# A change to a kernel

A Trainium2 kernel in raw Bass. Each change is traced through the code before it is run; then its result is given, and at the end why.

## The inputs

From the reference program:

~~~python
D_MODEL = 1024
BATCH = 1
SEQ = 512
DEPTH = 1
ATT_HEADS = 8
ATT_HEAD_DIM = 64
IDX_HEADS = 8
IDX_HEAD_DIM = 64
TOPK_MAX = 256
Q_BLOCK = 128
RET_HEADS = 4
RET_HEAD_DIM = 128
RET_CHUNK = 128
ROPE_THETA = 10000.0
ATT_WIDTH = ATT_HEADS * ATT_HEAD_DIM
RET_WIDTH = RET_HEADS * RET_HEAD_DIM
MIX_WIDTH = ATT_WIDTH + RET_WIDTH
IN_SPLITS = (ATT_WIDTH, ATT_WIDTH, ATT_WIDTH, IDX_HEADS * IDX_HEAD_DIM, IDX_HEAD_DIM, IDX_HEADS,
             RET_WIDTH, RET_WIDTH, RET_WIDTH, RET_WIDTH)
IN_WIDTH = sum(IN_SPLITS)
N_GROUPS = 4
EXPERTS_PER_GROUP = 8
N_EXPERTS = N_GROUPS * EXPERTS_PER_GROUP
EXPERT_TOPK = 2
D_EXPERT = 256
N_MOD = 6
EPS = 1e-6
kernel_name = 'hybrid_dsa_retention_hmoe_block'
_drawn_inputs = setup_inputs
def setup_inputs(seed: int = 0) -> dict:
    key = jax.random.key(seed)
    ks = jax.random.split(key, 20)
    f32 = jnp.float32
    nrm = lambda k, shape, s: jax.random.normal(k, shape, f32) * s
    L = DEPTH
    x = jax.random.normal(ks[0], (BATCH, SEQ, D_MODEL), f32)
    c = jax.random.normal(ks[1], (BATCH, D_MODEL), f32)
    positions = (jax.random.randint(ks[2], (BATCH, 1), 0, 1024) + jnp.arange(SEQ)[None, :]).astype(jnp.int32)
    return {
        'x': x,
        'c': c,
        'positions': positions,
        'g_pre_mix': 1.0 + nrm(ks[3], (L, D_MODEL), 0.05),
        'w_ada': nrm(ks[4], (L, D_MODEL, N_MOD * D_MODEL), 0.5 * D_MODEL ** -0.5),
        'b_ada': nrm(ks[5], (L, N_MOD * D_MODEL), 0.02),
        'w_in': nrm(ks[6], (L, D_MODEL, IN_WIDTH), D_MODEL ** -0.5),
        'w_out': nrm(ks[7], (L, MIX_WIDTH, D_MODEL), MIX_WIDTH ** -0.5),
        'g_post_mix': 1.0 + nrm(ks[8], (L, D_MODEL), 0.05),
        'g_pre_ffn': 1.0 + nrm(ks[9], (L, D_MODEL), 0.05),
        'w_group': nrm(ks[10], (L, D_MODEL, N_GROUPS), D_MODEL ** -0.5),
        'b_group': nrm(ks[11], (L, N_GROUPS), 0.01),
        'w_expert': nrm(ks[12], (L, D_MODEL, N_EXPERTS), D_MODEL ** -0.5),
        'b_expert': nrm(ks[13], (L, N_EXPERTS), 0.01),
        'w_gate_exp': nrm(ks[14], (L, N_EXPERTS, D_MODEL, D_EXPERT), D_MODEL ** -0.5),
        'w_up_exp': nrm(ks[15], (L, N_EXPERTS, D_MODEL, D_EXPERT), D_MODEL ** -0.5),
        'w_down_exp': nrm(ks[16], (L, N_EXPERTS, D_EXPERT, D_MODEL), D_EXPERT ** -0.5),
        'g_post_ffn': 1.0 + nrm(ks[17], (L, D_MODEL), 0.05),
    }
def setup_inputs(seed=0):
    import zlib
    import numpy as np
    out = dict(_drawn_inputs(seed))
    spreads = {}
    factors = {'b_group': 3.057, 'b_expert': 2.802, 'g_post_ffn': 3.832}
    for name, (base, spread) in spreads.items():
        noise = np.random.default_rng([zlib.crc32(name.encode()), seed]).standard_normal(out[name].shape)
        drawn = base * np.exp(spread * noise) if base else spread * noise
        out[name] = __import__('jax').numpy.asarray(drawn.astype(out[name].dtype))
    for name, factor in factors.items():
        out[name] = (out[name] * factor).astype(out[name].dtype)
    return out
~~~

## The kernel

This version passes the check below. Parts that the changes do not touch are left out, as marked.

~~~python
from contextlib import ExitStack
import math
import numpy as np
import concourse.bass as bass
from concourse import mybir
P = 128
D = 1024
S = 512
NB = S // P
KD = D // P
HEADS, DH = 8, 64
RHEADS, RDH = 4, 128
TOPK = min(256, S // 4)
NG, EPG = 4, 8
# ... lines 15 to 22 left out
MAGIC = 1.5 * 2.0 ** 23
TWO_PI = (6.28125, 0.0019350051879882812, 3.019916050268e-07)
# ... lines 25 to 30 left out
UNIT_OF = {p: u for u, places in enumerate(UNITS) for p in places}
NT = NU + NOV
NOBODY = 8 * S
RING = 4
# ... lines 35 to 37 left out
ACT = mybir.ActivationFunctionType
AX = mybir.AxisListType.X
F32 = mybir.dt.float32
I32 = mybir.dt.int32
U32 = mybir.dt.uint32
# ... lines 43 to 55 stand in the diff
C_EPS = C_KEY + NE
C_ZERO = C_EPS + 1
NCONST = C_ZERO + 1
def shape_constants():
    c = np.zeros((P, NCONST), np.float32)
# ... lines 61 to 65 left out
    c[:, C_FREQ:C_FREQ + 64] = np.float32(10000.0) ** (-np.arange(64, dtype=np.float32) / np.float32(64))
# ... lines 67 to 78 left out
class Plan:
    def __init__(self):
        self.bank, self.before, last = {}, {}, {}
        self.tp, self.sc, self.rope, self.unit, self.scores = {}, {}, {}, {}, 0
        self.v = {}
        def use(name, bank, width=1):
            self.bank[name] = bank
            self.before[name] = [last[b] for b in range(bank, bank + width) if b in last]
            for b in range(bank, bank + width):
                last[b] = name
        def turn(name):
            self.tp[name] = len(self.tp)
            use(name, 2 + self.tp[name] % 2)
# ... lines 92 to 95 left out
            self.scores += 1
        def step(*name):
            self.steps.append(name)
        self.steps = []
        waiting = None
# ... lines 101 to 107 stand in the diff
            name = ("unit", s, b)
            self.unit[name] = n
            use(name, n % 2)
            step(*name)
            if waiting:
# ... lines 113 to 118 left out
            if s in ("vr", "va"):
# ... lines 120 to 143 left out
            if s in ("ka", "va", "kr") and b == NB - 1:
                m = {"ka": 2, "va": 3, "kr": 4}[s]
# ... lines 146 to 177 left out
def build(nc, t, out):
    plan = Plan()
    steps = plan.steps
    with ExitStack() as ctx:
        def sb(name, words, dt=F32, parts=P):
            return ctx.enter_context(nc.sbuf_tensor(name, [parts, words], dt))
        def sem(name):
            return ctx.enter_context(nc.semaphore(name))
# ... lines 186 to 193 left out
        accB = sb("accB", D)
# ... lines 195 to 198 left out
        cst = sb("cst", NCONST)
        cosT = sb("cosT", NB * 64)
        sinT = sb("sinT", NB * 64)
        sm = sb("sm", 256)
        rb = sb("rb", 36)
        posi = sb("posi", NB, I32)
# ... lines 205 to 210 left out
        hT3 = hT[:, :].rearrange("p (k t) -> p k t", k=KD)
        ident = cst[:, C_ID:C_ID + P]
        ones = cst[:, C_ONES:C_ONES + P]
        qaT = work[:, 0:2048].rearrange("p (c t) -> p c t", c=4)
        kaT = work[:, 2048:4096].rearrange("p (c t) -> p c t", c=4)
        va = work[:, 4096:6144].rearrange("p (b e) -> p b e", b=NB)
# ... lines 217 to 219 left out
        xn = work[:, 0:4096].rearrange("p (b d) -> p b d", b=NB)
# ... lines 221 to 227 left out
        vr = tail(2).rearrange("p (b e) -> p b e", b=NB)
        gr = tail(3).rearrange("p (b e) -> p b e", b=NB)
        def chunk(n, cols=512):
            s = n % RING
            return ring[:, s * SLOT:s * SLOT + KD * cols].rearrange("p (k n) -> p k n", k=KD)
# ... lines 233 to 240 left out
        cc, sc_, cg, cb = cols(0, 8), cols(8, 8), cols(16, 8), cols(24, 16)
        gs1, sh1 = cols(40, 8), cols(48, 8)
        ss1, r1 = cols(56, 4), cols(60, 4)
        posf = cols(64, 4)
# ... lines 245 to 251 left out
        modA_s = cols(222, 16)
        yss, yr = cols(238, 4), cols(242, 4)
        top8 = cols(248, 8)
        x_in, decay_in, x_again = sem("x_in"), sem("decay_in"), sem("x_again")
        cst_in, c_in, pre_in, post_in = sem("cst_in"), sem("c_in"), sem("pre_in"), sem("post_in")
        landed = [sem(f"landed{s}") for s in range(RING)]
# ... lines 258 to 263 stand in the diff
        modA_done, gs_ready = sem("modA_done"), sem("gs_ready")
        unit_done, tp_done, sc_done, o_done = sem("unit_done"), sem("tp_done"), sem("sc_done"), sem("o_done")
        rope_ab, roped = sem("rope_ab"), sem("roped")
        evac = sem("evac")
        v_ready = sem("v_ready")
# ... lines 269 to 283 left out
        xg_in = [sem(f"xg_in{i}") for i in range(RING)]
        gu_in = [sem(f"gu_in{i}") for i in range(RING)]
        down_in = [sem(f"down_in{i}") for i in range(RING)]
# ... lines 287 to 301 left out
        g2_in, accB_clear, bias_in = sem("g2_in"), sem("accB_clear"), sem("bias_in")
        y_base = sem("y_base")
        h2_dram = nc.dram_tensor("h2_rows", [S, D], F32, kind="Internal").ap()
        y_dram = nc.dram_tensor("pair_rows", [2 * S, D], F32, kind="Internal").ap()
        w_ada = t["w_ada"].rearrange("l (p k) n -> (l p) k n", k=KD)
# ... lines 307 to 315 left out
            return t[name].rearrange("l (p k) -> (l p) k", k=KD)
        def prow(ap, n):
            return ap.broadcast_to([P, n])
        block = ctx.enter_context(nc.Block())
        def bank(use):
# ... lines 321 to 328 stand in the diff
                return v_ready, plan.v[use] + 1
            if kind == "unit":
                return g_ready, use[2] + 1
            return {"modA": lambda: (gs_ready, 2),
                    "router": lambda: (lg_ready, 1),
                    "MOD": lambda: (mod_ready, 2 * (use[1] - 2) + use[2] + 1),
                    "idx": lambda: (relu_ready, IHEADS.index(use[1:]) + 1),
                    "ret": lambda: (it_ready, NB * use[1] + use[2] + 1),
                    "reto": lambda: (R_ready, use[1] + 1),
                    "att": lambda: (att_max, use[1] + 1),
                    "atto": lambda: (att_ready, use[1] + 1),
                    "wout": lambda: (mix_n, use[1] + 1)}[kind]()
        def take(pe, use):
            for earlier in plan.before[use]:
                pe.wait_ge(*read_out(earlier))
            return ps[plan.bank[use]]
        def used_up(item):
            kind, what = item
            if kind == "ada":
                return ada_done, what + 1
            if kind == "in":
# ... lines 350 to 356 stand in the diff
        EG = [work[:, 2048 + i * F:2048 + (i + 1) * F] for i in range(2)]
        HID = [work[:, 2560 + i * F:2560 + (i + 1) * F] for i in range(2)]
        HT = [work[:, 8192 + i * KF * P:8192 + (i + 1) * KF * P].rearrange("p (i c) -> p i c", i=KF) for i in range(2)]
        XT_BANK, GU_BANK, HT_BANK, Y_BANK = (2, 3), (4, 5), 1, (0, 6, 7)
        YG = [at.rearrange("p (j d) -> p j d", j=2) for at in (work[:, 4 * D:6 * D], work[:, 6 * D:8 * D],
                                                               hT[:, 0:2 * D], hT[:, 2 * D:4 * D])]
        def load_gate_up(sp, e, s, signal):
            w = KD * F
            base = s * SLOT
            sp.dma_start(ring[:, base:base + w], pick(wg_d, e)).then_inc(signal, 16)
            sp.dma_start(ring[:, base + w:base + 2 * w], pick(wu_d, e)).then_inc(signal, 16)
        def load_down(sp, e, s, signal):
            sp.dma_start(ring[:, s * SLOT + 2 * KD * F:(s + 1) * SLOT], pick(wd_d, e)).then_inc(signal, 16)
        def pick(ap, e):
            return ap[e, :, :] if isinstance(e, int) else ap[bass.ds(e, 1), :, :].rearrange("a p n -> (a p) n")
        def land(eng, n):
            extra = 16 if n == AT[("router", 0)] else 0
            eng.wait_ge(landed[n % RING], 16 * (n // RING + 1) + extra)
        def iT(h, j):
            at = (0, 512, 896, 1152)[j] + (h % 2) * 1280
            return retbuf[:, at:at + S - j * P]
        zero = cst[:, C_ZERO:C_ZERO + 1]
        eps = cst[:, C_EPS:C_EPS + 1]
        def each_overflow(eng, work_on):
            eng.wait_ge(ctl_ready, 1)
            count = eng.value_load(ctl[0:1, NOV:NOV + 1], min_val=0, max_val=NOV)
            with eng.If(count > 0):
                with eng.Fori(0, count) as o:
# ... lines 385 to 399 left out
        LG, GMAX, GSUBV, GEXV, GSUM, GTOP = rt(0, 36), rt(144, 1), rt(152, NG), rt(168, NG), rt(184, 1), rt(188, 1)
# ... lines 401 to 419 left out
        def _(sp):
            sp.dma_start(cst[:, :], t["cst"]).then_inc(cst_in, 16)
            for n, (kind, what) in enumerate(ITEMS):
                s = n % RING
# ... lines 424 to 430 stand in the diff
                elif kind == "out":
                    sp.dma_start(chunk(n), w_out[:, :, what * 512:(what + 1) * 512]).then_inc(landed[s], 16)
                else:
# ... lines 434 to 442 stand in the diff
            sp.wait_ge(it_ready, NB * RHEADS)
            sp.dma_start(x3, t["x"].rearrange("a (b p) d -> (a p) b d", p=P)).then_inc(x_again, 16)
            sp.wait_ge(ret_ready, NB)
            for e in range(RING):
                sp.wait_ge(*used_up(ITEMS[len(ITEMS) - RING + e]))
                load_gate_up(sp, e, e, gu_in[e])
                load_down(sp, e, e, down_in[e])
            sp.wait_ge(order_ready, 1)
            for u in range(UNIT_OF[RING], NU):
                named = []
                for place in UNITS[u]:
                    before = UNIT_OF[place - RING]
                    named.append(sp.value_load(ctl[0:1, NOV + 1 + place:NOV + 2 + place], min_val=0, max_val=NE - 1))
                    sp.wait_ge(gu_mm, before + 1)
                    load_gate_up(sp, named[-1], place % RING, gu_in[place % RING])
                for place, e in zip(UNITS[u], named):
                    sp.wait_ge(y_mm, 2 * UNIT_OF[place - RING] + 2)
                    load_down(sp, e, place % RING, down_in[place % RING])
            sp.wait_ge(y_mm, 2 * NU)
            def overflow(o):
                sp.wait_ge(ov_go, o + 1)
                e = sp.value_load(ctl[0:1, bass.ds(o, 1)], min_val=0, max_val=NE - 1)
                load_gate_up(sp, e, 0, ov_w)
                load_down(sp, e, 0, ov_w)
            each_overflow(sp, overflow)
            for b in range(NB):
                sp.wait_ge(o_add, b + 1)
                sp.dma_start(out_blocks[b], YG[b][:, 1, :]).then_inc(o_out, 16)
            sp.wait_ge(o_out, 16 * NB)
        @block.tensor
        def _(pe):
            def chunk_unit(name, b):
                n = AT[("in", name)]
                width = KW if name == "kw" else 512
# ... lines 477 to 486 stand in the diff
            def turn(name, b):
                use = ("turn", name, b)
                r = plan.rope[("unit", name, b)]
                o = take(pe, use)
                pe.wait_ge(roped, r + 1)
                src = ropebuf[:, 1024 + (r % 2) * 512:1536 + (r % 2) * 512]
                for c in range(1 if name == "kw" else 4):
                    mm = pe.transpose(o[:, c * P:(c + 1) * P], src[:, c * P:(c + 1) * P], ident)
                mm.then_inc(tp_done, 1)
            def sum_mod(m):
                pe.wait_ge(ada_done, 2 * m + 2)
                o = bank(("modA",))
                a = accA[:, m, :].rearrange("p (q k) -> p k q", k=KD)
                for k in range(KD):
                    mm = pe.matmul(o[:, m * KD + k:m * KD + k + 1], a[:, k, :], ones[:, 0:1], start=True, stop=True)
# ... lines 502 to 515 stand in the diff
                for n in range(2):
                    o = take(pe, ("MOD", m, n))
                    pe.matmul(o[:, :], ones, accB[:, n * 512:(n + 1) * 512], start=True, stop=True).then_inc(mod_done, 1)
            def idx(b, h):
                n = (b + 1) * P
                lo = DH * (h % 2)
                o = take(pe, ("idx", b, h))
                pe.wait_ge(*brought(("turn", "qi", b)))
                pe.matmul(o[:, 0:n], qiT[lo:lo + DH, h // 2, b * P:(b + 1) * P], kiT[lo:lo + DH, 0:n],
                          start=True, stop=True).then_inc(sc_done, 1)
            def ret_scores(h):
                if h == 0:
                    pe.wait_ge(*brought(("turn", "kr", NB - 1)))
                for j in range(NB):
                    n = S - j * P
                    o = take(pe, ("ret", h, j))
                    pe.matmul(o[:, 0:n], krT[:, h, j * P:(j + 1) * P], qrT[:, h, j * P:S], start=True,
                              stop=True).then_inc(sc_done, 1)
            def ret_values(h):
                o = take(pe, ("reto", h))
                pe.wait_ge(it_ready, NB * (h + 1))
                pe.wait_ge(v_ready, 2 * NB)
                for i in range(NB):
                    for j in range(i + 1):
                        mm = pe.matmul(o[:, i * P:(i + 1) * P], iT(h, j)[:, (i - j) * P:(i - j + 1) * P],
                                       vr[:, j, h * RDH:(h + 1) * RDH], start=(j == 0), stop=(j == i))
                mm.then_inc(o_done, 1)
            def turn_ret(b):
                o = take(pe, ("rett", b))
                pe.wait_ge(ret_ready, b + 1)
                for c in range(4):
                    mm = pe.transpose(o[:, c * P:(c + 1) * P], Rsb[:, b, c * P:(c + 1) * P], ident)
                mm.then_inc(tp_done, 1)
            def att_scores(u):
# ... lines 550 to 552 left out
                o = take(pe, ("att", u))
                pe.wait_ge(*brought(("turn", "qa", b)))
                pe.matmul(o[:, 0:n], qaT[lo:lo + DH, h // 2, b * P:(b + 1) * P], kaT[lo:lo + DH, h // 2, 0:n],
                          start=True, stop=True).then_inc(sc_done, 1)
            def att_turn(u):
                b, h = AHEADS[u]
                o = take(pe, ("pt", u))
                pe.wait_ge(att_exp, u + 1)
                for j in range(b + 1):
                    mm = pe.transpose(o[:, j * P:(j + 1) * P], PEX[u % 2][:, j * P:(j + 1) * P], ident)
                mm.then_inc(tp_done, 1)
            def att_values(u):
                b, h = AHEADS[u]
                if h == 0:
                    take(pe, ("atto", b))
                    pe.wait_ge(v_ready, b + 1)
                o = bank(("atto", b))
                pe.wait_ge(*brought(("pt", u)))
# ... lines 571 to 574 left out
            def turn_att(b):
# ... lines 576 to 579 left out
                mm.then_inc(tp_done, 1)
            def project():
                def wout(b, ks):
                    if b == 0 and ks[0] == 0:
                        pe.wait_ge(*brought(("attt", NB - 1)))
# ... lines 585 to 596 left out
                def turn_h2(b):
                    pe.wait_ge(h2_ready, b + 1)
                    for q in range(2):
# ... lines 600 to 603 left out
                        mm.then_inc(tp_done, 1)
                def route(b):
                    pe.wait_ge(*brought(("h2", b, 1)))
# ... lines 607 to 618 left out
                pe.wait_ge(*brought(("rett", NB - 1)))
# ... lines 620 to 665 left out
            def turn_x(u):
                pe.wait_ge(xg_in[u % RING], 16 * (u // RING + 1))
# ... lines 668 to 676 left out
            def gate_up(u):
                for place in UNITS[u]:
                    pe.wait_ge(gu_in[place % RING], 32 * (place // RING + 1))
# ... lines 680 to 698 left out
            def down(u):
                for place in UNITS[u]:
                    pe.wait_ge(down_in[place % RING], 16 * (place // RING + 1))
                pe.wait_ge(ht_ev, u + 1)
                r = P // len(UNITS[u])
                for n in range(2):
# ... lines 705 to 708 left out
                    for i in range(KF):
                        for h, place in enumerate(UNITS[u]):
                            rows = slice(h * r, (h + 1) * r)
                            mm = pe.matmul(o[rows, :], HT[u % 2][:, i, rows],
                                           expert(place % RING)[2][:, i, n * 512:(n + 1) * 512],
# ... lines 714 to 725 left out
            def overflow(o):
                pe.wait_ge(ov_x, o * 16 + 16)
                rows = XG[0].rearrange("p (q k) -> p k q", k=KD)
                for k in range(KD):
                    mm = pe.transpose(ps[2 + k // 4][:, (k % 4) * P:(k % 4 + 1) * P], rows[:, k, :], ident)
# ... lines 731 to 738 left out
                for i in range(KF):
                    mm = pe.transpose(ps[HT_BANK][:, i * P:(i + 1) * P], v[:, i, :], ident)
# ... lines 741 to 751 left out
        def _(act):
            a = nc.scalar
            act.dma_start(cc, t["c"].rearrange("a (p k) -> (a p) k", k=KD)).then_inc(c_in, 16)
            act.dma_start(posi[:, :], t["positions"].rearrange("a (b p) -> (a p) b", p=P),
                          allow_slow_non_contiguous=True).then_inc(c_in, 16)
            act.dma_start(cg, pcol("g_pre_mix")).then_inc(pre_in, 16)
            act.dma_start(cb.rearrange("p (m k) -> p m k", m=2),
# ... lines 759 to 767 stand in the diff
            act.wait_ge(x_ss, NB)
            a.activation(r1, ss1, ACT.Sqrt, bias=eps, scale=1.0 / D).then_inc(x_sq, 1)
            act.wait_ge(x_r, 1)
            for b in range(NB):
                a.activation(xn[:, b, :], x3[:, b, :], ACT.Identity, bias=zero, scale=ss1[:, b:b + 1]).then_inc(x_n, 1)
            def bring(use, dst):
                act.wait_ge(tp_done, plan.tp[use] + 1)
                n = dst.shape[1] if len(dst.shape) == 2 else dst.shape[1] * dst.shape[2]
                src = bank(use)[:, 0:n]
# ... lines 777 to 787 stand in the diff
            act.dma_start(rb[:, NG:NG + NE], prow(t["b_expert"], NE)).then_inc(post_in, 16)
            into = {"qi": qiT, "qr": qrT, "kr": krT, "ka": kaT, "qa": qaT}
            for s in steps:
                if s in plan.v:
                    name, b = s[1:]
                    act.wait_ge(unit_done, plan.unit[s] + 1)
                    a.activation((vr if name == "vr" else va)[:, b, :], bank(s)[:, :], ACT.Copy).then_inc(v_ready, 1)
                elif s[0] == "unit" and s[1] == "gr":
                    act.wait_ge(unit_done, plan.unit[s] + 1)
                    a.activation(gr[:, s[2], :], bank(s)[:, :], ACT.Exp, scale=-1.0).then_inc(g_exp, 1)
                elif s[0] == "turn":
                    name, b = s[1:]
                    if name == "kw":
# ... lines 801 to 803 left out
                elif s[0] == "idx":
                    b, h = s[1:]
                    i, n = IHEADS.index((b, h)), (b + 1) * P
                    act.wait_ge(sc_done, plan.sc[s] + 1)
                    if i >= 2:
                        act.wait_ge(relu_used, i - 1)
                    a.activation(RELU[i % 2][:, 0:n], bank(s)[:, 0:n], ACT.Relu).then_inc(relu_ready, 1)
                elif s[0] == "att":
# ... lines 812 to 815 left out
                    if u >= 2:
                        act.wait_ge(tp_done, plan.tp[("pt", u - 2)] + 1)
                    a.activation(PEX[u % 2][:, 0:n], SMX[u % 2][:, 0:n], ACT.Exp, bias=nmx[:, u % 2:u % 2 + 1],
                                 scale=-1.0, accum_out=rsum[:, b, h:h + 1]).then_inc(att_exp, 1)
                elif s[0] == "pt":
# ... lines 821 to 824 left out
                elif s[0] == "attt":
                    if s[1] == 0:
                        act.wait_ge(unit_done, len(plan.unit))
                    bring(s, hT3[:, 0:4, s[1] * P:(s[1] + 1) * P])
                elif s[0] == "reto":
                    h = s[1]
                    if h == 0:
                        act.wait_ge(sc_done, plan.sc[("att", NH - 1)] + 1)
                        act.dma_start(G2, prow(t["g_post_ffn"], D)).then_inc(g2_in, 16)
                    act.wait_ge(o_done, NH + h + 1)
                    a.activation(Rsb[:, :, h * RDH:(h + 1) * RDH],
                                 bank(s)[:, :].rearrange("p (b e) -> p b e", b=NB), ACT.Copy).then_inc(R_ready, 1)
                elif s[0] == "RETN":
                    act.wait_ge(ret_ss, RHEADS)
                    a.activation(rr, ssr, ACT.Sqrt, bias=eps, scale=1.0 / RDH).then_inc(ret_sq, 1)
                    for b in range(NB):
                        bring(("rett", b), hT3[:, 4:8, b * P:(b + 1) * P])
                elif s[0] == "OUT":
                    for b in range(NB + 1):
                        if b < NB:
# ... lines 845 to 848 left out
                            a.activation(rm[:, b:b + 1], ssm[:, b:b + 1], ACT.Sqrt, bias=eps,
                                         scale=1.0 / D).then_inc(mix_sq, 1)
# ... lines 851 to 855 left out
                        if b < NB:
# ... lines 857 to 859 left out
                            a.activation(r2[:, b:b + 1], ss2[:, b:b + 1], ACT.Sqrt, bias=eps,
                                         scale=1.0 / D).then_inc(res_sq, 1)
# ... lines 862 to 872 left out
            def gated(u):
# ... lines 874 to 876 left out
                a.activation(EG[u % 2], ps[GU_BANK[u % 2]][:, 0:F], ACT.Exp, scale=-1.0).then_inc(gu_exp, 1)
# ... lines 878 to 898 left out
            def overflow(o):
# ... lines 900 to 905 left out
                a.activation(EG[0], ps[4][:, 0:F], ACT.Exp, scale=-1.0).then_inc(ov_exp, 1)
# ... lines 907 to 916 left out
            for b in range(NB):
# ... lines 918 to 920 left out
                a.activation(yr[:, b:b + 1], yss[:, b:b + 1], ACT.Sqrt, bias=eps, scale=1.0 / D).then_inc(y_sq, 1)
        @block.vector
        def _(dve):
            v = nc.vector
            chained = [0]
            def link(ins):
                chained[0] += 1
                ins.then_inc(v_chain, 1)
                dve.wait_ge(v_chain, chained[0])
            def relay(ins, s, n):
                ins.then_inc(s, 1)
# ... lines 932 to 951 stand in the diff
            link(v.tensor_tensor(sc_, cc, ctmp[:, 0:8], ALU.mult))
            def ada(i, piece, pieces):
# ... lines 954 to 961 stand in the diff
                    if m < 2 and k == 0:
                        ins = v.tensor_scalar(acc, w[:, 0, :], sc_[:, 0:1], None, ALU.mult)
                    else:
                        ins = v.scalar_tensor_tensor(out=acc, in0=w[:, k, :], scalar=sc_[:, k:k + 1], in1=acc,
                                                     op0=ALU.mult, op1=ALU.add)
                    if k < KD - 1:
# ... lines 968 to 986 stand in the diff
                width = 64 if name == "kw" else 512
                heads, hd = width // d, d // 2
                dve.wait_ge(unit_done, plan.unit[s] + 1)
                if r == 0:
                    dve.wait_ge(trig_ready, 2)
                else:
                    dve.wait_ge(roped, r)
                src = bank(s)[:, 0:width].rearrange("p (h a i) -> p h a i", h=heads, a=2)
                for n, tab in enumerate((cosT, sinT)):
                    tb = tab[:, b * 64:(b + 1) * 64].rearrange("p (i e) -> p i e", e=64 // hd)[:, :, 0]
                    tb = tb.unsqueeze(1).unsqueeze(1).to_broadcast([P, heads, 2, hd])
                    dst = ropebuf[:, n * 512:n * 512 + width].rearrange("p (h a i) -> p h a i", h=heads, a=2)
                    if n == 1 and name == "kw":
                        v.tensor_scalar(wi[:, b, :], bank(s)[:, DH:KW], IDX_SCALE, None, ALU.mult)
                    ins = v.tensor_tensor(dst, src, tb, ALU.mult)
                ins.then_inc(rope_ab, 1)
            def mask_of(b):
                at = (None, 0, 256, 640)[b]
                return cst[:, C_CAUSAL:C_CAUSAL + P] if b == 0 else score[:, at:at + (b + 1) * P]
# ... lines 1006 to 1018 left out
            def first_best(x, best, marks, least, numbers, n, chosen):
                link(v.tensor_reduce(best.rearrange("p b n -> p (b n)"), x, AX, ALU.max))
                link(v.tensor_tensor(marks, x, best.to_broadcast([P, NB, n]), ALU.is_equal))
# ... lines 1022 to 1024 left out
                link(v.tensor_tensor(chosen, marks, least.to_broadcast([P, NB, n]), ALU.is_equal))
            def routing():
                def numbers(n):
                    return cst[:, C_IOTA:C_IOTA + n].unsqueeze(1).to_broadcast([P, NB, n])
# ... lines 1029 to 1031 left out
                relay(v.tensor_tensor(LG, bank(("router",))[:, 0:144].rearrange("p (b n) -> p b n", b=NB),
                                      rb[:, :].unsqueeze(1).to_broadcast([P, NB, NG + NE]), ALU.add), lg_ready, 1)
                first_best(LG[:, :, 0:NG], GMAX, GT, GM, numbers(NG), NG, SG)
                v.tensor_tensor(GSUBV, LG[:, :, 0:NG], GMAX.to_broadcast([P, NB, NG]), ALU.subtract).then_inc(g_sub, 1)
                prod = retbuf[:, 384:512].rearrange("p (b e g) -> p b e g", b=NB, e=EPG)
                for b in range(NB):
                    last = v.tensor_tensor(prod[:, b, :, :], LG[:, b, NG:].rearrange("p (g e) -> p e g", g=NG),
                                           SG[:, b, :].unsqueeze(1).to_broadcast([P, EPG, NG]), ALU.mult)
# ... lines 1040 to 1044 left out
                v.tensor_tensor(flat(DSUB), flat(EMAX2), flat(EMAX), ALU.subtract).then_inc(d_sub, 1)
                for b in range(NB):
                    for oh, o in ((OH1, O1), (OH2, O2)):
                        last = v.tensor_tensor(oh[:, b, :].rearrange("p (g e) -> p g e", g=NG),
# ... lines 1049 to 1114 left out
                v.tensor_tensor(IN_TILE, IN_TILE, cst[:, C_PAIR:C_PAIR + 2 * NB].unsqueeze(2).to_broadcast(
                    [P, 2 * NB, NT]), ALU.mult).then_inc(slot_ready, 1)
                dve.wait_ge(table_done, 1)
                o = bank(("table",))[:, 0:NT]
# ... lines 1119 to 1122 left out
            for s in steps:
                if s in plan.rope:
                    rotate(s)
                elif s in plan.v:
                    pass
                elif s[0] == "unit":
                    b = s[2]
                    dve.wait_ge(g_exp, b + 1)
                    link(v.tensor_scalar(gr[:, b, :], gr[:, b, :], 1.0, None, ALU.add))
                    link(v.reciprocal(gr[:, b, :], gr[:, b, :]))
                    relay(v.tensor_tensor(gr[:, b, :], bank(s)[:, :], gr[:, b, :], ALU.mult), g_ready, b + 1)
                elif s[0] == "idx":
                    b, h = s[1:]
                    i = IHEADS.index((b, h))
# ... lines 1137 to 1139 left out
                    if h == 0:
                        relay(v.tensor_scalar(m, r, wi[:, b, h:h + 1], None, ALU.mult), relu_used, i + 1)
                    else:
                        relay(v.scalar_tensor_tensor(out=m, in0=r, scalar=wi[:, b, h:h + 1], in1=m, op0=ALU.mult,
                                                     op1=ALU.add), relu_used, i + 1)
                    if h == HEADS - 1:
                        link(v.tensor_tensor(m[:, b * P:n], m[:, b * P:n], cst[:, C_CAUSAL:C_CAUSAL + P], ALU.add))
                elif s[0] == "att":
# ... lines 1148 to 1150 left out
                    dve.wait_ge(sc_done, plan.sc[s] + 1)
                    if u == 0:
                        dve.wait_ge(x_n, NB)
                    if u >= 2:
                        dve.wait_ge(att_exp, u - 1)
                    v.tensor_tensor_reduce(SMX[u % 2][:, 0:n], bank(s)[:, 0:n], mask_of(b),
                                           -ATT_SCALE, 3.0e38, ALU.add, ALU.min,
                                           nmx[:, u % 2:u % 2 + 1]).then_inc(att_max, 1)
                elif s[0] == "pv" and AHEADS[s[1]][1] == HEADS - 1:
# ... lines 1160 to 1162 left out
                    link(v.reciprocal(rinv, rsum[:, b, :]))
                    dve.wait_ge(o_done, u + 1)
                    v.tensor_tensor(ato[:, b, :].rearrange("p (h e) -> p h e", h=HEADS),
                                    bank(("atto", b))[:, :].rearrange("p (h e) -> p h e", h=HEADS),
                                    rinv.unsqueeze(2).to_broadcast([P, HEADS, DH]), ALU.mult).then_inc(att_ready, 1)
# ... lines 1168 to 1174 stand in the diff
                    if h == 0:
                        dve.wait_ge(decay_in, 16)
                    if h == 1:
                        dve.wait_ge(o_done, NH)
                    if h >= 2:
                        dve.wait_ge(o_done, NH + h - 1)
                    for j in range(NB):
                        n = S - j * P
                        dve.wait_ge(sc_done, plan.sc[("ret", h, j)] + 1)
                        v.tensor_tensor(iT(h, j), bank(("ret", h, j))[:, 0:n], decay[:, h, 0:n],
                                        ALU.mult).then_inc(it_ready, 1)
                elif s[0] == "reto":
                    h = s[1]
                    if h == 0:
                        dve.wait_ge(roped, len(plan.rope))
# ... lines 1190 to 1193 left out
                    relay(v.tensor_reduce(ssr[:, h * NB:(h + 1) * NB], sq, AX, ALU.add), ret_ss, h + 1)
                    if h == 2:
                        for g in range(3):
                            Rg = Rsb[:, :, g * RDH:(g + 1) * RDH]
                            ins = v.tensor_tensor(Rg, Rg, gr[:, :, g * RDH:(g + 1) * RDH], ALU.mult)
                        link(ins)
                    elif h == 3:
                        link(v.tensor_tensor(R, R, gr[:, :, h * RDH:(h + 1) * RDH], ALU.mult))
                elif s[0] == "RETN":
                    dve.wait_ge(ret_sq, 1)
                    link(v.reciprocal(ssr, rr))
                    by_block = ssr.rearrange("p (h b) -> p b h", h=RHEADS)
                    for b in range(NB):
                        R = Rsb[:, b, :].rearrange("p (h e) -> p h e", h=RHEADS)
                        v.tensor_tensor(R, R, by_block[:, b, :].unsqueeze(2).to_broadcast([P, RHEADS, RDH]),
                                        ALU.mult).then_inc(ret_ready, 1)
                elif s[0] == "MOD":
                    m = s[1]
                    dve.wait_ge(mod_done, 2 * (m - 2) + 2)
                    if m < 5:
                        v.memset(accB[:, :], 0.0).then_inc(accB_clear, 1)
                    if m == 2:
                        dve.wait_ge(post_in, 64)
                    for n in range(2):
                        c = slice(n * 512, (n + 1) * 512)
                        o = bank(("MOD", m, n))
                        if m == 2:
                            ins = v.tensor_tensor(G1[:, c], o, G1[:, c], ALU.mult)
                        elif m == 3:
                            ins = v.tensor_copy(T2[:, c], o)
                        elif m == 4:
                            ins = v.scalar_tensor_tensor(out=S2[:, c], in0=o, scalar=1.0, in1=S2[:, c], op0=ALU.add,
                                                         op1=ALU.mult)
                        else:
                            dve.wait_ge(g2_in, 16)
                            ins = v.tensor_tensor(G2[:, c], o, G2[:, c], ALU.mult)
                        ins.then_inc(mod_ready, 1)
                elif s[0] == "OUT":
                    for b in range(NB):
# ... lines 1233 to 1243 left out
                        if b >= 2:
                            dve.wait_ge(tp_done, plan.tp[("h2", b - 2, 1)] + 1)
# ... lines 1246 to 1250 left out
            def gate(u):
# ... lines 1252 to 1255 left out
                v.reciprocal(e, e).then_inc(gu_step, 1)
# ... lines 1257 to 1271 left out
            def overflow(o):
# ... lines 1273 to 1275 left out
                v.reciprocal(EG[0], EG[0]).then_inc(ov_step, 1)
# ... lines 1277 to 1284 left out
            for b in range(NB + 1):
                if b < NB:
# ... lines 1287 to 1289 left out
                    relay(v.scalar_tensor_tensor(out=y[:, 0, :], in0=y[:, 0, :], scalar=wts[:, b, 0:1], in1=y[:, 1, :],
                                                 op0=ALU.mult, op1=ALU.add), yw_ready, b + 1)
                if b >= 1:
                    q, y = b - 1, YG[b - 1]
                    dve.wait_ge(y_sq, q + 1)
                    link(v.reciprocal(yss[:, q:q + 1], yr[:, q:q + 1]))
# ... lines 1296 to 1299 left out
        def _(pool):
            g = nc.gpsimd
            def rotate(s):
                name, b = s[1:]
                r, d = plan.rope[s], ROPE[name]
                width = 64 if name == "kw" else 512
# ... lines 1306 to 1308 left out
                if r >= 2:
                    pool.wait_ge(tp_done, plan.tp[turns[r - 2]] + 1)
                xc, xs_ = (ropebuf[:, n * 512:n * 512 + width].rearrange("p (h a i) -> p h a i", h=heads, a=2)
                           for n in range(2))
                for copy in range(2 if name == "kw" else 1):
                    dst = ropebuf[:, at + copy * 64:at + copy * 64 + width].rearrange("p (h a i) -> p h a i", h=heads,
                                                                                      a=2)
                    g.tensor_tensor(dst[:, :, 0, :], xc[:, :, 0, :], xs_[:, :, 1, :], ALU.subtract)
                    ins = g.tensor_tensor(dst[:, :, 1, :], xc[:, :, 1, :], xs_[:, :, 0, :], ALU.add)
                ins.then_inc(roped, 1)
            def bias(m):
# ... lines 1320 to 1325 stand in the diff
                    rotate(s)
                if s[0] == "MOD" and s[1] < 5:
                    bias(s[1] + 1)
            for b in range(NB):
                pool.wait_ge(h2_ready, b + 1)
# ... lines 1331 to 1335 left out
            def gather(u):
                if u >= RING:
                    pool.wait_ge(xt_mm, 2 * (u - RING) + 2)
                    pool.wait_ge(xg_in[u % RING], 16 * (u // RING))
                g.indirect_dma_start(out=XG[u % RING], out_offset=None, in_=h2_dram,
                                     in_offset=bass.IndirectOffsetOnAxis(ap=tok_t[:, u:u + 1], axis=0),
                                     bounds_check=token_bound, oob_is_err=False).then_inc(xg_in[u % RING], 16)
# ... lines 1343 to 1348 left out
            for u in range(RING):
                gather(u)
            for u in range(NU):
                if u + RING < NU:
                    gather(u + RING)
# ... lines 1354 to 1376 left out
INPUTS = ["x", "c", "positions", "g_pre_mix", "w_ada", "b_ada", "w_in", "w_out", "g_post_mix", "g_pre_ffn", "w_group",
          "b_group", "w_expert", "b_expert", "w_gate_exp", "w_up_exp", "w_down_exp", "g_post_ffn"]
def kernel(**inputs):
# ... lines 1380 to 1382 left out
    cst, decay = shape_constants()
    given = {name: np.ascontiguousarray(inputs[name]) for name in INPUTS}
    given.update(cst=cst, decay=decay)
# ... lines 1386 to 1393 left out
~~~

## The check

Each version is built for the chip and then run in the instruction-level simulator with its race detector on. The run must end, and the outputs must be finite and agree with the reference within bounds. A version can fail by a data race, a semaphore race, a deadlock, NaN or inf, wrong values, a read of memory that it has not written, or a refusal by the build. The simulator fills memory that was never written with NaN and refuses most reads of bytes that still belong to an earlier tile.

## Change 1, to the kernel above

~~~diff
--- before.py
+++ after.py
@@ -43,13 +43,14 @@
 COL = {"qa": 0, "ka": 512, "va": 1024, "qi": 1536, "kw": 2048, "qr": 2120, "kr": 2632, "vr": 3144, "gr": 3656}
 KW = DH + HEADS
 ROPE = {"kw": DH, "qi": DH, "qa": DH, "ka": DH, "qr": RDH, "kr": RDH}
-KINDS = ["kw", "qi", "ka", "qa", "va", "qr", "kr", "vr", "gr"]
-ITEMS = ([("ada", 0), ("ada", 1), ("ada", 2), ("ada", 3), ("in", "kw"), ("in", "qi"), ("ada", 4), ("in", "ka"),
+KINDS = ["qi", "kw", "ka", "qa", "va", "qr", "kr", "vr", "gr"]
+ITEMS = ([("ada", 0), ("ada", 1), ("ada", 2), ("ada", 3), ("in", "qi"), ("in", "kw"), ("ada", 4), ("in", "ka"),
           ("ada", 5), ("in", "qa"), ("ada", 6), ("in", "va"), ("ada", 7), ("in", "qr"), ("ada", 8), ("in", "kr"),
           ("ada", 9), ("in", "vr"), ("ada", 10), ("in", "gr"), ("ada", 11), ("out", 0), ("out", 1), ("router", 0)])
 AT = {item: n for n, item in enumerate(ITEMS)}
 assert len(ITEMS) % RING == 0 and NE % RING == 0
 EARLY = len(ITEMS) // RING
+ADA_BESIDE = {kind: 4 + i for i, kind in enumerate(k for k in KINDS if k != "kw")}
 C_ID, C_CAUSAL, C_LT, C_ONES, C_FREQ, C_IOTA = 0, 128, 256, 384, 512, 576
 C_PAIR = C_IOTA + P
 C_KEY = C_PAIR + 2 * NB
@@ -101,7 +102,7 @@
         use(("modA",), 6)
         for k in range(KD):
             self.tp[("x", k)] = k
-            use(("x", k), (0, 1, 2, 3, 4, 5, 7, 0)[k])
+            use(("x", k), (2, 3, 4, 5, 7, 1, 2, 3)[k])
         units = [(s, b) for s in KINDS for b in range(NB)]
         idx_from, att_from, ret_from = units.index(("ka", 0)), units.index(("va", 1)), units.index(("gr", 1))
         for n, (s, b) in enumerate(units):
@@ -258,6 +259,8 @@
         ada_done = sem("ada_done")
         v_chain = sem("v_chain")
         c_exp, c_silu = sem("c_exp"), sem("c_silu")
+        half_in = [sem(f"half_in{s}") for s in range(RING)]
+        x_evA, x_evV, root_set = sem("x_evA"), sem("x_evV"), sem("root_set")
         x_ss, x_sq, x_r, x_n = sem("x_ss"), sem("x_sq"), sem("x_r"), sem("x_n")
         wout_done = sem("wout_done")
         ang_ready, trig_ready = sem("ang_ready"), sem("trig_ready")
@@ -321,8 +324,10 @@
             return ps[plan.bank[use]]
         def read_out(use):
             kind = use[0]
+            if kind == "x":
+                return (x_evA, x_evV)[use[1] % 2], use[1] // 2 + 1
             if use in plan.tp:
-                return evac, plan.tp[use] + 1
+                return evac, plan.tp[use] + 1 - KD
             if use in plan.rope:
                 return rope_ab, plan.rope[use] + 1
             if use in plan.v:
@@ -350,7 +355,7 @@
                 return unit_done, plan.unit[("unit", what, NB - 1)] + 1
             return (wout_done, NB) if kind == "out" else (router_done, NB)
         def brought(use):
-            return evac, plan.tp[use] + 1
+            return evac, plan.tp[use] + 1 - KD
         XG = [work[:, (4 + i) * D:(5 + i) * D] for i in range(RING)]
         XT = [hT[:, i * KD * P:(i + 1) * KD * P].rearrange("p (k c) -> p k c", k=KD) for i in range(2)]
         YO = [work[:, i * D:(i + 1) * D] for i in range(2)]
@@ -424,7 +429,12 @@
                 if n >= RING:
                     sp.wait_ge(*used_up(ITEMS[n - RING]))
                 if kind == "ada":
-                    sp.dma_start(chunk(n), w_ada[:, :, what * 512:(what + 1) * 512]).then_inc(landed[s], 16)
+                    parts = 2 if n < RING else 1
+                    for i in range(parts):
+                        ks = slice(i * KD // parts, (i + 1) * KD // parts)
+                        sp.dma_start(chunk(n)[:, ks, :],
+                                     w_ada[:, ks, what * 512:(what + 1) * 512]).then_inc(
+                                         landed[s] if i == parts - 1 else half_in[s], 16)
                 elif kind == "in":
                     width = KW if what == "kw" else 512
                     sp.dma_start(chunk(n, width), w_in[:, :, COL[what]:COL[what] + width]).then_inc(landed[s], 16)
@@ -434,9 +444,9 @@
                     r = chunk(n, NG + NE)
                     sp.dma_start(r[:, :, 0:NG], w_grp).then_inc(landed[s], 16)
                     sp.dma_start(r[:, :, NG:NG + NE], w_exp).then_inc(landed[s], 16)
-                if (kind, what) == ("ada", 1):
+                if (kind, what) == ("ada", 2):
                     sp.dma_start(x3, t["x"].rearrange("a (b p) d -> (a p) b d", p=P)).then_inc(x_in, 16)
-                if (kind, what) == ("in", "kw"):
+                if (kind, what) == ("in", "ka"):
                     sp.wait_ge(x_n, NB)
                     sp.dma_start(xs[:, 2048:4096], t["decay"]).then_inc(decay_in, 16)
             sp.wait_ge(tp_done, plan.tp[("pt", NH - 1)] + 1)
@@ -477,10 +487,10 @@
                 w = chunk(n, width)
                 if b == 0:
                     land(pe, n)
-                    if name == "kw":
-                        pe.wait_ge(*brought(("x", KD - 1)))
                 o = take(pe, ("unit", name, b))
                 for k in range(KD):
+                    if (name, b) == (KINDS[0], 0):
+                        pe.wait_ge(*read_out(("x", k)))
                     mm = pe.matmul(o[:, 0:width], hT3[:, k, b * P:(b + 1) * P], w[:, k, :], start=(k == 0),
                                    stop=(k == KD - 1))
                 mm.then_inc(unit_done, 1)
@@ -502,14 +512,22 @@
                 mm.then_inc(modA_done, 1)
             pe.wait_ge(cst_in, 16)
             sum_mod(0)
-            pe.wait_ge(x_n, NB)
-            for k in range(KD):
-                if k == KD - 1:
+            def turn_in(k, b):
+                o = bank(("x", k))
+                v = xn[:, b, :].rearrange("p (q k) -> p k q", k=KD)
+                return pe.transpose(o[:, b * P:(b + 1) * P], v[:, k, :], ident)
+            for b in range(NB):
+                if b == NB - 1:
                     sum_mod(1)
-                o = take(pe, ("x", k))
+                pe.wait_ge(x_n, b + 1)
+                for k in range(KD - 2):
+                    mm = turn_in(k, b)
+                    if b == NB - 1:
+                        mm.then_inc(tp_done, 1)
+            for k in range(KD - 2, KD):
+                take(pe, ("x", k))
                 for b in range(NB):
-                    v = xn[:, b, :].rearrange("p (q k) -> p k q", k=KD)
-                    mm = pe.transpose(o[:, b * P:(b + 1) * P], v[:, k, :], ident)
+                    mm = turn_in(k, b)
                 mm.then_inc(tp_done, 1)
             def mod(m):
                 pe.wait_ge(ada_done, 2 * m + 2)
@@ -759,9 +777,9 @@
                           b_ada[0:2, :].rearrange("m (p k) -> p m k", k=KD)).then_inc(pre_in, 16)
             act.wait_ge(c_in, 32)
             a.activation(ctmp[:, 0:8], cc, ACT.Exp, scale=-1.0).then_inc(c_exp, 1)
-            act.wait_ge(ang_ready, 1)
-            a.activation(sinT[:, :], sinT[:, :], ACT.Sin).then_inc(trig_ready, 1)
-            a.activation(cosT[:, :], cosT[:, :], ACT.Sin).then_inc(trig_ready, 1)
+            act.wait_ge(cst_in, 16)
+            a.activation(r1, eps.to_broadcast([P, NB]), ACT.Sqrt, bias=eps).then_inc(root_set, 1)
+            act.wait_ge(root_set, 1)
             act.wait_ge(x_in, 16)
             for b in range(NB):
                 a.activation(xn[:, b, :], x3[:, b, :], ACT.Square, accum_out=ss1[:, b:b + 1]).then_inc(x_ss, 1)
@@ -777,11 +795,14 @@
                 if len(dst.shape) == 3:
                     src = src.rearrange("p (c t) -> p c t", c=dst.shape[1])
                 a.activation(dst, src, ACT.Copy).then_inc(evac, 1)
+            act.wait_ge(ang_ready, 1)
+            a.activation(sinT[:, :], sinT[:, :], ACT.Sin).then_inc(trig_ready, 1)
+            a.activation(cosT[:, :], cosT[:, :], ACT.Sin).then_inc(trig_ready, 1)
             act.wait_ge(gs_ready, 2)
-            for k in range(KD):
+            for k in range(0, KD, 2):
                 act.wait_ge(tp_done, k + 1)
                 a.activation(hT3[:, k, :], bank(("x", k))[:, :], ACT.Identity, bias=sh1[:, k:k + 1],
-                             scale=gs1[:, k:k + 1]).then_inc(evac, 1)
+                             scale=gs1[:, k:k + 1]).then_inc(x_evA, 1)
             act.dma_start(G1[:, :], prow(t["g_post_mix"], D)).then_inc(post_in, 16)
             act.dma_start(S2[:, :], prow(t["g_pre_ffn"], D)).then_inc(post_in, 16)
             act.dma_start(rb[:, 0:NG], prow(t["b_group"], NG)).then_inc(post_in, 16)
@@ -932,20 +953,6 @@
                 dve.wait_ge(s, n)
             dve.wait_ge(cst_in, 16)
             dve.wait_ge(c_in, 32)
-            link(v.tensor_copy(posf, posi[:, :]))
-            for b in range(NB):
-                last = v.tensor_scalar(sinT[:, b * 64:(b + 1) * 64], cst[:, C_FREQ:C_FREQ + 64], posf[:, b:b + 1], None,
-                                       ALU.mult)
-            link(last)
-            link(v.tensor_scalar(cosT[:, :], sinT[:, :], 1.0 / (2 * math.pi), MAGIC, ALU.mult, ALU.add))
-            link(v.tensor_scalar(cosT[:, :], cosT[:, :], MAGIC, None, ALU.subtract))
-            for part in TWO_PI:
-                link(v.scalar_tensor_tensor(out=sinT[:, :], in0=cosT[:, :], scalar=-part, in1=sinT[:, :], op0=ALU.mult,
-                                            op1=ALU.add))
-            link(v.tensor_scalar(sinT[:, :], sinT[:, :], 3.1415925, -3.1415925, ALU.min, ALU.max))
-            link(v.scalar_tensor_tensor(out=cosT[:, :], in0=sinT[:, :], scalar=-1.0, in1=sinT[:, :], op0=ALU.mult,
-                                        op1=ALU.min))
-            v.tensor_scalar(cosT[:, :], cosT[:, :], math.pi / 2, None, ALU.add).then_inc(ang_ready, 1)
             dve.wait_ge(c_exp, 1)
             link(v.tensor_scalar(ctmp[:, 8:16], ctmp[:, 0:8], 1.0, None, ALU.add))
             link(v.reciprocal(ctmp[:, 0:8], ctmp[:, 8:16]))
@@ -954,8 +961,11 @@
                 m, half = i // 2, i % 2
                 acc = (accA[:, m, :] if m < 2 else accB[:, :])[:, half * 512:(half + 1) * 512]
                 w = chunk(AT[("ada", i)])
+                if m < 2:
+                    dve.wait_ge((half_in, landed)[piece][AT[("ada", i)]], 16)
+                elif piece == 0:
+                    land(dve, AT[("ada", i)])
                 if piece == 0:
-                    land(dve, AT[("ada", i)])
                     if m >= 2 and half == 0:
                         dve.wait_ge(bias_in, 16 * (m - 1))
                 for k in range(piece * KD // pieces, (piece + 1) * KD // pieces):
@@ -968,19 +978,40 @@
                         link(ins)
                 if piece == pieces - 1:
                     ins.then_inc(ada_done, 1)
-            v.memset(accB[:, :], 0.0).then_inc(accB_clear, 1)
+            def angles():
+                link(v.tensor_copy(posf, posi[:, :]))
+                for b in range(NB):
+                    last = v.tensor_scalar(sinT[:, b * 64:(b + 1) * 64], cst[:, C_FREQ:C_FREQ + 64], posf[:, b:b + 1], None,
+                                           ALU.mult)
+                link(last)
+                link(v.tensor_scalar(cosT[:, :], sinT[:, :], 1.0 / (2 * math.pi), MAGIC, ALU.mult, ALU.add))
+                link(v.tensor_scalar(cosT[:, :], cosT[:, :], MAGIC, None, ALU.subtract))
+                for part in TWO_PI:
+                    link(v.scalar_tensor_tensor(out=sinT[:, :], in0=cosT[:, :], scalar=-part, in1=sinT[:, :], op0=ALU.mult,
+                                                op1=ALU.add))
+                link(v.tensor_scalar(sinT[:, :], sinT[:, :], 3.1415925, -3.1415925, ALU.min, ALU.max))
+                link(v.scalar_tensor_tensor(out=cosT[:, :], in0=sinT[:, :], scalar=-1.0, in1=sinT[:, :], op0=ALU.mult,
+                                            op1=ALU.min))
+                v.tensor_scalar(cosT[:, :], cosT[:, :], math.pi / 2, None, ALU.add).then_inc(ang_ready, 1)
             for i in range(4):
-                if i == 2:
-                    dve.wait_ge(x_sq, 1)
-                    v.reciprocal(ss1, r1).then_inc(x_r, 1)
-                ada(i, 0, 1)
+                for piece in range(2):
+                    if (i, piece) == (3, 0):
+                        angles()
+                    if (i, piece) == (3, 1):
+                        dve.wait_ge(x_sq, 1)
+                        v.reciprocal(ss1, r1).then_inc(x_r, 1)
+                    ada(i, piece, 2)
             dve.wait_ge(pre_in, 32)
             dve.wait_ge(modA_done, 2)
             o = bank(("modA",))
             v.tensor_tensor(sh1, o[:, 0:KD], cb[:, 0:KD], ALU.add).then_inc(gs_ready, 1)
             link(v.tensor_tensor(modA_s[:, 0:KD], o[:, KD:2 * KD], cb[:, KD:2 * KD], ALU.add))
-            v.scalar_tensor_tensor(out=gs1, in0=modA_s[:, 0:KD], scalar=1.0, in1=cg, op0=ALU.add,
-                                   op1=ALU.mult).then_inc(gs_ready, 1)
+            relay(v.scalar_tensor_tensor(out=gs1, in0=modA_s[:, 0:KD], scalar=1.0, in1=cg, op0=ALU.add,
+                                         op1=ALU.mult), gs_ready, 2)
+            for k in range(1, KD, 2):
+                dve.wait_ge(tp_done, k + 1)
+                v.tensor_scalar(hT3[:, k, :], bank(("x", k))[:, :], gs1[:, k:k + 1], sh1[:, k:k + 1], ALU.mult,
+                                ALU.add).then_inc(x_evV, 1)
             def rotate(s):
                 name, b = s[1:]
                 r, d = plan.rope[s], ROPE[name]
@@ -1168,7 +1199,7 @@
                 elif s[0] == "fill":
                     kind, b = s[1:]
                     if kind != "kw" and b < NB - 1:
-                        ada(4 + KINDS.index(kind) - 1, b, NB - 1)
+                        ada(ADA_BESIDE[kind], b, NB - 1)
                     select_keys({"qa": 4, "va": 4, "qr": 2, "kr": 2}.get(kind, 0))
                 elif s[0] == "ret":
                     h = s[1]
@@ -1320,6 +1351,7 @@
                 pool.wait_ge(accB_clear, m - 1)
                 pool.dma_start(accB[0:1, :], b_ada[m:m + 1, :]).then_inc(bias_in, 16)
             turns = [("turn",) + s[1:] for s in plan.rope]
+            g.memset(accB[:, :], 0.0).then_inc(accB_clear, 1)
             bias(2)
             for s in steps:
                 if s in plan.rope:
~~~

### Trace

**Step 1. Hunks.**
- Constants: qi goes before kw in `KINDS` and `ITEMS`; new `ADA_BESIDE`.
- Plan: x turns move to banks (2,3,4,5,7,1,2,3).
- Semaphores: `half_in[4]`, `x_evA`, `x_evV`, `root_set` are added.
- `read_out`/`brought`: x uses its own counters; `evac` targets drop by KD = 8.
- SP: the first four ada chunks are split in two; x is sent after ada 2, decay after ("in","ka").
- PE: unit (qi,0) waits per k; x transposes run block-major.
- ACT: an early Sqrt into `r1`; Sin moves later; x evacuation on even k only.
- DVE: angles move into the ada loop; ada runs in halves; x evacuation on odd k; the accB memset leaves.
- Pool: takes over the accB memset.

**Step 2. Half chunks.** For n = 0..3, part 0 moves k 0..3 and increments `half_in[s]`; part 1 moves k 4..7 and increments `landed[s]`. DVE waits `(half_in, landed)[piece][AT[("ada", i)]], 16`, with AT = 0, 1, 2, 3, so the indices fit RING. Piece 0 reads k 0..3, piece 1 reads k 4..7. Can n = 4 overwrite slot 0 while a half is in flight? SP waits `ada_done` 1, which DVE raises only after both waits. Slot 0 then reaches `landed` 32, what `land` asks for n = 4. At k = 3, `if k < KD - 1` still links, so the accumulator chain holds across pieces.

**Step 3. ACT start.** The Sqrt reads `eps` in cst. The old path reached cst through `ang_ready`; the new line `act.wait_ge(cst_in, 16)` covers that. `r1` is rewritten later, and `act.wait_ge(root_set, 1)` orders the two writes. The Squares write xn and `ss1`; `x_ss` at 4 gates the second Sqrt, and `x_sq` gates the DVE reciprocal. The Identities wait `x_r` before overwriting xn and reading `ss1`.

**Step 4. Could the start deadlock?** DVE runs ada 0, 1, 2, then `angles()`, then (3,0), then waits `x_sq` before (3,1). Up to `x_sq` ACT needs c_in, cst_in, its own root_set and x_ss, and x_in, which SP sends after ada 2 with no wait. PE does sum_mod(0) on `ada_done` 2, blocks 0..2 on `x_n` 1..3, then sum_mod(1) on `ada_done` 4. `x_n` depends on `x_r`, issued before (3,1), and (3,1) does not need PE. ACT waits `ang_ready` after the Identities, while angles come before the `x_sq` wait in DVE. SP's `x_n` wait at item 7 follows the issue of ada 4 at item 6. No cycle appears.

**Step 5. Angles.** `posf` needs posi and the sinT products need cst, both waited at DVE's top. Each step is linked; the final cosT write raises `ang_ready`. ACT's Sins raise `trig_ready` to 2, and the rotate with r = 0, now (qi,0), waits for exactly that.

**Step 6. x transposes and banks.** Blocks 0..3 write k 0..5 into banks 2, 3, 4, 5, 7, 1; modA sits in 6. At b = 3 each k raises `tp_done`, giving 1..6 in k order. For k = 6, `take` finds bank 2's last user ("x",0), so `x_evA` 1; for k = 7, bank 3's ("x",1), so `x_evV` 1. Then `tp_done` 7 and 8. ACT waits 1, 3, 5, 7 and DVE waits 2, 4, 6, 8. The skill page on PSUM makes two engines in one bank × quadrant an error; here each bank has one reader, and each reuse waits for it. ACT and DVE need `gs_ready` 2, which needs sum_mod(1), issued before x6 and x7; no loop.

**Step 7. DVE's own scalars.** DVE now reads gs1 and sh1 itself. The VectorE page warns that a same-engine scalar read can be stale. `relay(... gs_ready, 2)` waits for both increments, so sh1 and gs1 are complete. One PSUM tensor input and two fp32 [P,1] scalars are legal for `tensor_scalar`.

**Step 8. First unit.** (qi,0) goes to bank 0, which x no longer uses. Its loop waits x_evA 1, x_evV 1, ... x_evA 4, x_evV 4 before each k, so all hT is complete for later units too. (qi,1) goes to bank 1 and waits for ("x",5), `x_evV` 3, which is right. The first turn has tp 8, bank 2, and waits for x6, `x_evA` 4. Its evacuation makes `evac` 1 = 8 + 1 − 8. Printed readers use `brought` or `read_out`; a raw `evac` target in an omitted line cannot be ruled out.

**Step 9. Does idx still cover kiT?** `idx` waits only `brought(("turn", "qi", b))`. With kw first, that value also covered kw; now the qi turns have tp 8..11 and the kw turns 12..15, so the printed wait no longer covers kiT. Other PE waits must. Turn banks alternate: turn kw2 (tp 14) takes bank 2 from kw0, kw3 takes from kw1, ka0 from kw2, ka1 from kw3, each through `read_out` and `evac`. idx starts at unit ("ka",0), index 8. With a turn trailing its unit by one, turn kw2 is issued by unit 7, kw3 at unit 8, ka0 at unit 9, ka1 at unit 10. Heads of b = 0 need kw0, covered by turn kw2. If the 32 heads fit between unit 8 and att_from at 17, about four a unit, they fall so: b = 1 near unit 10, b = 2 near 12, b = 3 near 14, each after the covering turn. Even at eight a unit, b = 1 lands on 9, b = 2 on 10, b = 3 on 11. The exact pacing is in omitted lines, so this closes by the `take` in `turn` under that pacing only.

**Step 10. wi.** The kw rotate writes wi before its `rope_ab` increment, and DVE's rotate of (ka,0), r = 8, waits `roped` 8, after all kw rotates. idx reads wi after relu, whose matmul itself follows the kw turn.

**Step 11. Fills.** `ADA_BESIDE`: qi 4, ka 5, qa 6, va 7, qr 8, kr 9, vr 10, gr 11, the old numbers. ada 4 is item 6, needing only `ada_done` 3, so DVE blocking on it inside the qi fills frees itself. Item 8 (ada 5) waits for units qi, item 9 for units kw, both before the ka fills finish. MOD 2 after ka still finds `ada_done` 6.

**Step 12. accB.** Pool memset raises `accB_clear` to 1, then bias(2) waits it and writes row 0. DVE's first accB touch, ada 4 piece 0, waits `bias_in` 16, so it follows both. DVE's later clears come after that wait, making 2, 3, 4 in order; bias(3) waits 2.

**Step 13. Decay and xn reuse.** Decay overwrites xs after `x_n` 4, with ACT finished reading x3. Evacuations into work wait `tp_done` of 9 or more, after every xn transpose.

**Step 14. Weighing.** No fault is found in the printed lines. The riskiest new access is the idx read of kiT, closed by `take` in `turn` with alternating banks. What remains open is the hidden pacing and any hidden raw `evac` target. The forecast is a pass.

Verdict before the run: it passes the check (chance of passing: 83 in 100).

### Result

The version passed the check. It also gave the right result on a Trainium2 chip.

## Why change 1 passed

A near version failed with a semaphore race:

~~~text
SemaphoreRace: DVE (I-3605) waits for semaphore $107 landed0 >= 16, which can be met by SP (I-53) (incremented it to 16) and also by SP (I-54) (incremented it to 32): on hardware the wait may pass after either.
~~~

From that version to this one:

~~~diff
--- before.py
+++ after.py
@@ -260,4 +260,5 @@
         v_chain = sem("v_chain")
         c_exp, c_silu = sem("c_exp"), sem("c_silu")
+        half_in = [sem(f"half_in{s}") for s in range(RING)]
         x_evA, x_evV, root_set = sem("x_evA"), sem("x_evV"), sem("root_set")
         x_ss, x_sq, x_r, x_n = sem("x_ss"), sem("x_sq"), sem("x_r"), sem("x_n")
@@ -376,5 +377,5 @@
         def land(eng, n):
             extra = 16 if n == AT[("router", 0)] else 0
-            eng.wait_ge(landed[n % RING], 16 * (n // RING + 2) + extra)
+            eng.wait_ge(landed[n % RING], 16 * (n // RING + 1) + extra)
         def iT(h, j):
             at = (0, 512, 896, 1152)[j] + (h % 2) * 1280
@@ -433,5 +434,6 @@
                         ks = slice(i * KD // parts, (i + 1) * KD // parts)
                         sp.dma_start(chunk(n)[:, ks, :],
-                                     w_ada[:, ks, what * 512:(what + 1) * 512]).then_inc(landed[s], 16)
+                                     w_ada[:, ks, what * 512:(what + 1) * 512]).then_inc(
+                                         landed[s] if i == parts - 1 else half_in[s], 16)
                 elif kind == "in":
                     width = KW if what == "kw" else 512
@@ -961,5 +963,5 @@
                 w = chunk(AT[("ada", i)])
                 if m < 2:
-                    dve.wait_ge(landed[AT[("ada", i)]], 16 * (piece + 1))
+                    dve.wait_ge((half_in, landed)[piece][AT[("ada", i)]], 16)
                 elif piece == 0:
                     land(dve, AT[("ada", i)])
~~~

The place most easily broken is the halved load of the first four ada chunks. DVE starts on k 0..3 while the DMA for k 4..7 may still be in flight, so its first wait must mean the first half only.

The near version put both halves on one semaphore: `.then_inc(landed[s], 16)` for each, with DVE waiting `16 * (piece + 1)`. The message shows the flaw: DVE (I-3605) waits for landed0 >= 16, which SP I-53 or SP I-54 can meet. They bring the count to 16 and 32, so they are the first two DMAs on landed0, which in the near version are the two halves of ada 0. The rule is in the message, and the Trainium skill's page on DMA agrees: a DMA's 16 is a sum over engines that finish independently, and two DMAs in flight on one semaphore can fill each other's count.

This version sends part 0 to `half_in[s]` and part 1 to `landed[s]`, and DVE waits `(half_in, landed)[piece][AT[("ada", i)]], 16`. Each wait has one DMA that can meet it. Each slot's `landed` again gains 16 for its ada chunk, so `land` returns to `16 * (n // RING + 1)`, which is 32 for n = 4. That next load is issued only after `ada_done` 1, which follows both of DVE's waits.

The trace in hindsight. The forecast was right, and step 2 decides it: separate semaphores per half, indices 0 to 3, and `landed` 32 for n = 4. It counted the values but did not ask whether one shared semaphore would have raced.

Step 13 is false in "Evacuations into work wait `tp_done` of 9 or more": va is `work[:, 4096:6144]` and its evacuation waits `act.wait_ge(unit_done, plan.unit[s] + 1)`. It lies outside xn, `work[:, 0:4096]`, so nothing follows from the slip.

Step 9's "32 heads", with heads of b = 0 among them, does not fit the printed `mask_of`: it gives block 0 the causal constant and score columns only to blocks 1 to 3, so the idx heads are most likely 24, starting at b = 1.

Step 9 also rested on guessed pacing of the idx heads, and step 8 left a possible raw `evac` target in left-out lines. The pass settles both for the simulated check; on the chip only the right result is reported.

To carry over. When one load is split into two DMAs and the consumer starts after the first, check that the first wait's value can be met by that half alone, and that later counts on the old semaphore still add up.
